# A change to a kernel

A Trainium2 kernel in raw Bass. Each change is traced through the code before it is run; then its result is given, and at the end why.

## The inputs

From the reference program:

~~~python
D_MODEL = 1024
BATCH = 1
SEQ = 256
DEPTH = 1
N_HEADS = 8
N_KV_HEADS = 2
HEAD_DIM = 64
WINDOW = 128
BLOCK = 128
ATTN_Q = N_HEADS * HEAD_DIM
ATTN_KV = N_KV_HEADS * HEAD_DIM
N_BUCKETS = 32
MAX_EXACT = N_BUCKETS // 2
MAX_DISTANCE = 128
GM_WIDTH = 512
GM_GROUPS = 4
GM_GROUP_DIM = GM_WIDTH // GM_GROUPS
GM_CHUNK = 128
IN_WIDTH = ATTN_Q + 2 * ATTN_KV + 2 * GM_WIDTH + 2 * D_MODEL
N_GROUPS = 4
EXPERTS_PER_GROUP = 8
N_EXPERTS = N_GROUPS * EXPERTS_PER_GROUP
TOP_K = 2
D_EXPERT = 512
MOE_BLOCK = 128
EPS = 1e-6
NEG = -1e30
DEPTH_2 = 2
CHUNK = 64
CONV_CH = 512
CONV_WIDTH = 3
GLA_HEADS = 4
GLA_DK = 64
GLA_DV = 128
GLA_KW = GLA_HEADS * GLA_DK
GLA_VW = GLA_HEADS * GLA_DV
GATE_RANK = 16
GATE_NORMALIZER = 16.0
GATE_LOG_MIN = -1.0
MIX_WIDTH = CONV_CH + GLA_VW
IN_WIDTH_2 = 3 * CONV_CH + 2 * GLA_KW + 2 * GLA_VW + GATE_RANK
D_FF = 2816
N_EXPERTS_2 = 8
D_FF_EXPERT = 2816
N_DENSE = (DEPTH_2 + 1) // 2
N_MOE = DEPTH_2 // 2
LN_EPS = 1e-5
RMS_EPS = 1e-6
def setup_inputs(seed=0):
    out = dict(first_inputs(seed))
    for name, value in second_inputs(seed + 1).items():
        if name != "x":
            out[name + "_2"] = value
    return out
def setup_inputs(seed=0):
    import zlib
    import numpy as np
    out = dict(_drawn_inputs(seed))
    spreads = {}
    factors = {'sinks': 4.456,
     'gm_ln_g': 3.038,
     'gm_ln_b': 2.764,
     'b_router_g': 8.0,
     'b_router_e': 3.885,
     'gk_b_2': 7.548,
     'gla_norm_w_2': 5.591}
    for name, (base, spread) in spreads.items():
        noise = np.random.default_rng([zlib.crc32(name.encode()), seed]).standard_normal(out[name].shape)
        drawn = base * np.exp(spread * noise) if base else spread * noise
        out[name] = jnp.asarray(drawn.astype(out[name].dtype))
    for name, factor in factors.items():
        out[name] = (out[name] * factor).astype(out[name].dtype)
    return out
~~~

## The kernel

This version passes the check below. Parts that the changes do not touch are left out, as marked.

~~~python
from contextlib import ExitStack
import math
import numpy as np
import concourse.bass as bass
from concourse import mybir
F32 = mybir.dt.float32
I32 = mybir.dt.int32
ALU = mybir.AluOpType
ACT = mybir.ActivationFunctionType
AX = mybir.AxisListType.X
P = 128
HALF = 64
D = 1024
KD = D // P
T = 256
TT = T // P
CH = 512
SLOTS = 6
SLOT = KD * CH
FU = 256
# ... lines 21 to 28 left out
NE1 = NG * EG
F1 = 512
NE2 = 8
# ... lines 32 to 39 stand in the diff
SIDE2 = (0, 1, 2, 3, 0, 1, 2, 3, 0)
GH, DK, DV, CK = 4, 64, 128, 64
GK_DIV, GK_MIN = 16.0, -1.0
ALPHA = 4.0 ** 0.25
SH1, SC1, G1, SH2, SC2, G2 = range(6)
SQ, SK, SV, SGU, SGV, SGA, SGB = 0, 512, 640, 768, 1280, 1792, 2816
# ... lines 46 to 52 left out
class Count:
    def __init__(self, sem):
        self.sem, self.n = sem, 0
class Ring:
    def __init__(self):
        self.seq, self.loads = 0, [0] * SLOTS
    def take(self, dmas):
        i, s = self.seq, self.seq % SLOTS
        self.seq += 1
        self.loads[s] += 16 * dmas
        return s, self.loads[s], (i - SLOTS + 1 if i >= SLOTS else None)
    def loop(self, n, body):
        base, loads = self.seq, list(self.loads)
        per = 16 * (body // SLOTS)
        self.seq += n * body
        self.loads = [v + per * n for v in self.loads]
        def at(r, j):
            s = (base + j) % SLOTS
            return s, r * per + (loads[s] + 16 * (j // SLOTS + 1)), r * body + (base + j - SLOTS + 1)
        return at
def build(nc, a, out):
    with ExitStack() as ctx:
        def sb(name, shape, dt=F32):
            return ctx.enter_context(nc.sbuf_tensor(name, shape, dt))
        def sem(name):
            return ctx.enter_context(nc.semaphore(name))
        ring = sb("ring", [P, SLOTS, SLOT])
# ... lines 80 to 103 left out
        stat = sb("stat", [P, 128])
# ... lines 105 to 108 left out
        combine = sb("combine", [P, TT, NE1 + EPG1])
        slot_of = sb("slot_of", [P, TT, NE1 + EPG1])
        chosen_by = sb("chosen_by", [P, TT, NE1])
        fits = sb("fits", [P, 2], I32)
        iota = sb("iota", [P, SL])
# ... lines 114 to 172 left out
        silu_g = view(0, 2, 2 * T)
        hid = view(1024, 2, 4 * T)
        h_tok = view(3072, TT, D)
        xT = view(5120, KD, SL)
        y_slot = view(6144, D)
        pick = view(7168, TT, SL)
        pickw = view(7424, TT, SL)
        pickT = view(7680, TT, P)
        yT = view(7936, KD, CAP2)
        ada_w = view(3072, 2, KD, CH)
        ada_part = view(11264, 2, CH)
# ... lines 184 to 189 stand in the diff
              for ph in ("moe1", "ffn", "moe2")]
        ada_step, ada_cols, cleared = (sem(s) for s in ("ada_step", "ada_cols", "cleared"))
        ada_full = [sem(f"ada_full{i}") for i in range(2)]
        got_x, got_vec, got_pos, got_spatial, got_router, got_rows = (
            sem(s) for s in ("got_x", "got_vec", "got_pos", "got_spatial", "got_router", "got_rows"))
        got_layer, got_gains = sem("got_layer"), sem("got_gains")
        stored = sem("stored")
        consts_step, first_consts, bias_started, consts_ready = (
            sem(s) for s in ("consts_step", "first_consts", "bias_started", "consts_ready"))
        dist_ready, bias_pool, pool_step = sem("dist_ready"), sem("bias_pool"), sem("pool_step")
        act_step = sem("act_step")
# ... lines 201 to 204 left out
        S = {s: Count(sem(s)) for s in names}
        H = {s: c.sem for s, c in S.items()}
        silu_c, exps_done, sink_exp, gk_e, gk_l, router_exp = (
            sem(s) for s in ("silu_c", "exps_done", "sink_exp", "gk_e", "gk_l", "router_exp"))
        block = ctx.enter_context(nc.Block())
        def chunk_k(w, c0, c1):
            return w.rearrange("(k p) n -> p k n", p=P)[:, :, c0:c1]
        def slot(s, kt, cols):
            return ring[:, s, 0:kt * cols].rearrange("p (k n) -> p k n", k=kt)
# ... lines 214 to 223 stand in the diff
        A_MIX = [A_FIRST + 12 * layer for layer in range(2)]
        W_OUT_CUTS = [(0, 512), (512, 1024)]
        @block.sync
        def _(sp):
            r = Ring()
            def load(parts):
                s, _, free = r.take(len(parts))
                if free is not None:
                    sp.wait_ge(ring_free, free)
# ... lines 233 to 238 left out
            def load_chunks(w, c0, c1):
                for c in range(c0, c1):
                    load([chunk_k(w, c * CH, (c + 1) * CH)])
            def load_ada2(c0, c1):
                load_chunks(a["ada_w_2"][0], c0, c1)
            def load_at(at, i, j, src):
                s, _, free = at(i, j)
                kt, n = src.shape[1], src.shape[2]
# ... lines 247 to 255 stand in the diff
            sp.wait_ge(got_spatial, 32)
            load_chunks(a["w_ada"][0], 1, 4)
            w = a["w_in"][0]
            s, _, free = r.take(8)
            assert free is None
# ... lines 261 to 287 left out
            for layer in range(2):
# ... lines 289 to 292 left out
                if layer == 0:
# ... lines 294 to 296 left out
                    def load_chunk(c):
                        if c < 2:
                            sp.wait_ge(H["mix_ready"], 2)
                        else:
                            sp.wait_ge(ada_step, KD * (c - 1))
                        sp.dma_start(ada_w[:, c % 2, :, :], chunk_k(a["ada_w_2"][1], c * CH, (c + 1) * CH))\
                          .then_inc(ada_full[c % 2], 16)
                    for u, n in enumerate(W2):
# ... lines 305 to 308 left out
                            load_chunk(2 * u - 2)
                            load_chunk(2 * u - 1)
# ... lines 311 to 325 stand in the diff
        @block.gpsimd
        def _(pool):
# ... lines 328 to 417 left out
        def _(act):
# ... lines 419 to 438 left out
            act.activation(csT[:, 1, :], colA[:, 72:80], ACT.Silu).then_inc(silu_c, 1)
# ... lines 440 to 495 left out
            def dense_silu(q, i, per):
                for j in range(per):
                    act.wait_ge(q["gate_full"], i * per + (j + 1))
                    act.activation(silu_g[:, j % 2, :], ps[:, 4, :], ACT.Silu).then_inc(q["silu_done"], 1)
            def slot_silu(q, i, per, j, n):
                act.wait_ge(q["gate_full"], i * per + (j + 1))
                act.activation(silu_g[:, j % 2, 0:n], ps[:, 6, 0:n], ACT.Silu).then_inc(q["silu_done"], 1)
            def first_experts():
# ... lines 504 to 506 left out
                with act.If(flag == 1):
                    with act.Fori(0, NE1 // 2) as i:
                        for a_ in range(2):
                            slot_silu(q, i, 2, a_, F1 // P * CAP1)
                with act.Else():
                    with act.Fori(0, NE1 // 2) as i:
                        dense_silu(q, i, 2 * F1 // FU)
            def second_experts():
                q = PH[2]
                act.wait_ge(H["fits_ready"], 2)
# ... lines 517 to 524 stand in the diff
            def tokens():
                for t in range(TT):
                    for half in range(2):
# ... lines 528 to 538 left out
            for layer in range(2):
# ... lines 540 to 552 left out
                for t in range(TT):
                    bank = group()
                    act.activation(sg_tok[:, t, :], ps[:, bank, :], ACT.Silu).then_inc(a_free, 1)
# ... lines 556 to 571 left out
        def _(dve):
            nv, nf = [0], [0]
            def step(ins, name="dve_step", wait=True):
                c = S[name]
                c.n += 1
                ins.then_inc(c.sem, 1)
                if wait:
                    dve.wait_ge(c.sem, c.n)
# ... lines 580 to 891 left out
            def slots(layer, ne, cap, extra):
# ... lines 893 to 896 left out
                else:
                    step(dve.memset(ps[:, 4:6, 0:4 * CAP2], 0.0), wait=False)
                b = group()
                step(dve.memset(slot_of[:, :, ne:ne + extra], -1.0), wait=False)
                step(dve.memset(combine[:, :, ne:ne + extra], 0.0))
                place = slot_of[:, :, 0:ne]
# ... lines 903 to 911 left out
            def ada_sums(c):
# ... lines 913 to 915 left out
                part = ada_part[:, c % 2, :]
                for k in range(KD):
# ... lines 918 to 920 left out
                    else:
                        ins = dve.scalar_tensor_tensor(out=part, in0=src, scalar=csT[:, 1, k:k + 1],
                                                       in1=part, op0=ALU.mult, op1=ALU.add)
                    ins.then_inc(ada_step, 1)
                    dve.wait_ge(ada_step, KD * c + k + 1)
            def dense_product(q, i, per, j, unit, h):
                dve.wait_ge(q["silu_done"], i * per + (j + 1))
                dve.wait_ge(q["up_full"], i * per + (j + 1))
# ... lines 929 to 935 stand in the diff
                        ins = dve.scalar_tensor_tensor(out=dst, in0=ps[:, 2 * t + half, :], scalar=weight(t),
                                                       in1=dst, op0=ALU.mult, op1=ALU.add)
                ins.then_inc(q["y_free"], 1)
                dve.wait_ge(q["y_free"], e + 1)
            def weight_of(e):
                return lambda t: combine[:, t, bass.ds(e, 1)]
# ... lines 942 to 944 left out
            def side_free(q, banks, ins, i, k):
                ins.then_inc(q["side_free"], 1)
                dve.wait_ge(q["side_free"], i * len(banks) + (len(banks) + k + 1))
            def build_picks(q, g, epg, cap):
                for a_ in range(epg):
                    for t in range(TT):
                        place = slot_of[:, t, bass.ds(g * epg + a_, 1)]
                        weight = combine[:, t, bass.ds(g * epg + a_, 1)]
                        dve.tensor_scalar(pickw[:, t, a_ * cap:(a_ + 1) * cap], iota[:, 0:cap], place, weight,
                                          ALU.is_equal, ALU.mult)
                        ins = dve.tensor_scalar(pick[:, t, a_ * cap:(a_ + 1) * cap], iota[:, 0:cap], place, None,
                                                ALU.is_equal)
                ins.then_inc(q["pick_ready"], 1)
            def dispatched(q, banks, i, k, width):
                for c in range(2):
                    b = side(q, banks, i, k + c)
                    side_free(q, banks, dve.tensor_copy(xT[:, 4 * c:4 * c + 4, 0:width],
                                                        ps[:, b, 0:4 * width].rearrange("p (a b) -> p a b", a=4)), i, k + c)
# ... lines 963 to 972 left out
            def slot_product(q, i, per, j, n):
                dve.wait_ge(q["silu_done"], i * per + (j + 1))
                dve.wait_ge(q["up_full"], i * per + (j + 1))
                dve.tensor_tensor(hid[:, j % 2, 0:n], silu_g[:, j % 2, 0:n], ps[:, 7, 0:n], ALU.mult)\
                   .then_inc(q["hid_ready"], 1)
            def first_slots(q, cap):
                width = EPG1 * cap
                build_picks(q, 0, EPG1, cap)
                dve.memset(stat[:, 126:127], 0.0).then_inc(q["side_free"], 5)
                dispatched(q, SIDE1, -1, 5, width)
                dve.memset(stat[:, 127:128], 0.0).then_inc(q["y_free"], 1)
                with dve.Fori(0, NE1 // 2) as i:
# ... lines 985 to 990 left out
                    dve.wait_ge(ring_free, i * 6 + (MOE1_SEQ + 6))
                    for half in range(2):
                        ins = dve.tensor_copy(y_slot[0:width, half * CH:(half + 1) * CH], ps[0:width, 4 + half, :])
                    ins.then_inc(q["y_free"], 1)
                combined(q, SIDE1, NE1 // 2, 0)
            def first_all(q):
                per = 2 * F1 // FU
                with dve.Fori(0, NE1 // 2) as i:
# ... lines 999 to 1026 stand in the diff
                    ins.then_inc(q["y_free"], 1)
                    dve.wait_ge(q["y_free"], i * 2 + 2)
                    dve.memset(ps[:, 4:6, 0:4 * cap], 0.0).then_inc(q["y_free"], 1)
                slotted(NE2)
                combined(q, SIDE2, NE2, 2)
            def second_all(q):
# ... lines 1033 to 1039 stand in the diff
                    first_slots(PH[0], CAP1)
                with dve.Else():
                    first_all(PH[0])
# ... lines 1043 to 1060 left out
            for layer in range(2):
# ... lines 1062 to 1174 left out
                if layer == 0:
# ... lines 1176 to 1183 left out
                    for t in range(TT):
                        for half in range(2):
                            dve.wait_ge(PH[1]["y_full"], 2 * t + half + 1)
# ... lines 1187 to 1190 left out
                    dve.memset(stat[:, 122:123], 0.0).then_inc(PH[1]["y_free"], 1)
                else:
# ... lines 1193 to 1216 left out
                    layer_norm(D, x, LN_EPS)
                    gain_x()
                    step(dve.memset(stat[:, 121:122], 0.0), "x_ready")
        @block.tensor
        def _(pe):
# ... lines 1222 to 1244 stand in the diff
                nv[0] += 1
                return (nv[0] - 1) % 4
# ... lines 1247 to 1251 left out
            def take(dmas=1):
                s, full, _ = r.take(dmas)
                pe.wait_ge(ring_full[s], full)
                return s
# ... lines 1256 to 1300 left out
            def feature_major(w, rhs, tiles, bank, cols=lambda f: f * P, kt=KD, m=P):
                for i, f in enumerate(tiles):
                    for k in range(kt):
                        last = mm(ps[0:m, bank, i * T:(i + 1) * T], w[:, k, cols(f):cols(f) + m], rhs(k),
                                         start=(k == 0), stop=(k == kt - 1))
                return last
# ... lines 1307 to 1311 left out
            def h_rhs(k):
# ... lines 1313 to 1324 left out
            for g in range(2):
                feature_major(slot(s, KD, CH), h_rhs, (2 * g, 2 * g + 1), gv_()).then_inc(v_full, 1)
# ... lines 1327 to 1334 left out
            for g in range(2):
                feature_major(slot(s, KD, CH), h_rhs, (2 * g, 2 * g + 1), ga_()).then_inc(a_full, 1)
            free()
            s = take()
            for t in range(TT):
                token_major(h_lhs, slot(s, KD, CH), t, 0, CH, ga_()).then_inc(a_full, 1)
            free()
            for part in range(2):
                ada_chunks(0, 4)
                for c in range(2):
                    s = take()
                    for g in range(2):
                        feature_major(slot(s, KD, CH), h_rhs, (2 * g, 2 * g + 1), ga_()).then_inc(a_full, 1)
# ... lines 1348 to 1371 left out
            for g in range(4):
                feature_major(slot(s, 4, D), lambda k: guT[:, k, :], (2 * g, 2 * g + 1), gv_(), kt=4).then_inc(v_full, 1)
# ... lines 1374 to 1396 left out
            for g in range(4):
                feature_major(slot(s, 4, D), lambda k: yaT[:, k, :], (2 * g, 2 * g + 1), gv_(), kt=4).then_inc(v_full, 1)
# ... lines 1399 to 1412 left out
            def router(w, n):
                bank = gv_()
                for t in range(TT):
# ... lines 1416 to 1440 stand in the diff
                    last = mm(ps[:, 6, 4 * c + f:4 * c + f + 1], ada_part[:, c % 2, f * P:(f + 1) * P], ones[:, 0:1],
                              start=True, stop=True)
                last.then_inc(ada_cols, 1)
            def full_at(at, i, j):
                s, full, _ = at(i, j)
                pe.wait_ge(ring_full[s], full)
                return s
            def first_all(q, at):
                per = 2 * F1 // FU
# ... lines 1450 to 1470 stand in the diff
                used = same[-1] + n if same else max(j for j in range(k, n) if banks[j] == banks[k])
                pe.wait_ge(q["side_free"], i * n + (used + 1))
                return banks[k]
            def dispatch(q, banks, i, k, picks, width):
                pe.wait_ge(q["pick_ready"], picks)
                for c in range(2):
                    bank = side(q, banks, i, k + c)
                    for kt in range(4):
                        for t in range(TT):
                            last = mm(ps[:, bank, kt * width:(kt + 1) * width],
                                      h_tok[:, t, (4 * c + kt) * P:(4 * c + kt + 1) * P], pick[:, t, 0:width],
                                      start=(t == 0), stop=(t == TT - 1))
                    last.then_inc(q["side_full"], 1)
            def first_dispatch(q, banks, k, width):
                pe.wait_ge(q["pick_ready"], 1)
# ... lines 1486 to 1492 left out
            def combine_(q, banks, i, k, width):
                for c in range(4):
                    t, half = c // 2, c % 2
                    mm(ps[:, side(q, banks, i, k + c), :], pickT[0:width, t, :], y_slot[0:width, half * CH:(half + 1) * CH],
                       start=True, stop=True).then_inc(q["side_full"], 1)
            def weights_turned(q, banks, i, k, width):
                bank = side(q, banks, i, k)
                for t in range(TT):
                    last = tr(ps[0:width, bank, t * P:(t + 1) * P], pickw[:, t, 0:width], ident[:, :])
                last.then_inc(q["side_full"], 1)
# ... lines 1503 to 1510 left out
            def gate_in(q, s, n, i, per, j, cap, at):
                if j:
                    pe.wait_ge(q["silu_done"], i * per + j)
                by_halves(s, n, 6, cap, at).then_inc(q["gate_full"], 1)
                free()
            def up_in(q, s, n, i, per, j, cap, at):
                if j:
                    pe.wait_ge(q["hid_ready"], i * per + j)
                by_halves(s, n, 7, cap, at).then_inc(q["up_full"], 1)
            def first_slots(q, at, cap):
                width, kf = EPG1 * cap, F1 // P
                first_dispatch(q, SIDE1, 5, width)
                with pe.Fori(0, NE1 // 2) as i:
                    pe.wait_ge(q["side_free"], i * 7 + 7)
                    gate_in(q, full_at(at, i, 0), F1, i, 2, 0, cap, 0)
                    up_in(q, full_at(at, i, 1), F1, i, 2, 0, cap, 0)
                    pe.wait_ge(q["y_free"], i + 1)
# ... lines 1528 to 1535 left out
                    pe.wait_ge(q["hid_ready"], i * 2 + 2)
                    for half in range(2):
                        for f in range(kf):
                            for a_ in range(2):
                                last = mm(ps[a_ * cap:(a_ + 1) * cap, 4 + half, :], hid[:, a_, f * cap:(f + 1) * cap],
                                          slot(rows[a_], kf, D)[:, f, half * CH:(half + 1) * CH],
                                          start=(f == 0), stop=(f == kf - 1))
                    last.then_inc(ring_free, 2)
# ... lines 1544 to 1562 stand in the diff
                        bank = side(q, SIDE2, i, half)
                        for j in range(4):
# ... lines 1565 to 1587 stand in the diff
                pe.wait_ge(q["side_free"], 9 * (NE2 + 1) + 6)
            def settled():
                assert not owed[0]
                pe.wait_ge(v_free, nv[0])
                pe.wait_ge(a_free, na[0])
            def first_experts():
                assert r.seq == MOE1_SEQ
                at = r.loop(NE1 // 2, 6)
                settled()
                flag = pe.value_load(fits[0:1, 0:1], min_val=0, max_val=1)
                with pe.If(flag == 1):
                    first_slots(PH[0], at, CAP1)
                with pe.Else():
# ... lines 1601 to 1613 stand in the diff
                        bank = ga_()
                        for j in range(4):
                            last = tr(ps[:, bank, j * P:(j + 1) * P], hT[:, 4 * half + j, t * P:(t + 1) * P], ident[:, :])
# ... lines 1617 to 1630 left out
            for layer in range(2):
# ... lines 1632 to 1634 left out
                feature_major(glow_w, h_rhs, (0,), gv_(), cols=lambda f: 0, m=16).then_inc(v_full, 1)
                def features():
                    s = take()
                    for g in range(2):
                        feature_major(slot(s, KD, CH), h_rhs, (2 * g, 2 * g + 1), gv_()).then_inc(v_full, 1)
# ... lines 1640 to 1642 left out
                for g in range(2):
                    feature_major(w, h_rhs, (2 * g, 2 * g + 1), gv_()).then_inc(v_full, 1)
# ... lines 1645 to 1667 left out
                for t in range(TT):
                    token_major(h_lhs, slot(s, KD, CH), t, 0, CH, gv_()).then_inc(v_full, 1)
# ... lines 1670 to 1691 left out
                for par in range(2):
                    base, bank = DK * par, gv_()
                    for t in range(TT):
                        for f in range(2):
                            at = (2 * t + f) * P
                            hd = 2 * f + par
                            last = mm(ps[:, bank, at:at + DV], scT[:, par, 2 * t + f, :],
                                      v2[:, t, hd * DV:(hd + 1) * DV], start=True, stop=False,
                                      skip_group_check=True)
                            for c in (2 * t, 2 * t + 1):
# ... lines 1702 to 1704 left out
                                last = mm(ps[ob:ob + CK, bank, at:at + DV],
                                          q2T[base:base + DK, f, c * CK:(c + 1) * CK],
                                          state[base:base + DK, c - 1, f, :], start=False, stop=True,
                                          skip_group_check=True)
                    last.then_inc(v_full, 1)
                s = take()
                for t in range(TT):
                    token_major(h_lhs, slot(s, KD, CH), t, 0, CH, ga_()).then_inc(a_full, 1)
# ... lines 1713 to 1735 left out
                if layer == 0:
# ... lines 1737 to 1739 left out
                    assert r.seq == FFN_SEQ
                    last_u = len(W2) - 1
                    before = [(), (0,), (2,), (4, 5), (6, 7), (8, 9)]
                    behind = [(), (1,), (3,), (), (), (10,)]
                    for u, n in enumerate(W2):
# ... lines 1745 to 1755 stand in the diff
                        for half in range(2):
                            for u in (last_u - 1, last_u):
                                kf = W2[u] // P
                                for f in range(kf):
                                    last = mm(ps[:, 2 * t + half, :], hid[:, u % 2, f * T + t * P:f * T + (t + 1) * P],
                                              slot(rows[u % 2], kf, D)[:, f, half * CH:(half + 1) * CH],
                                              start=False, stop=(u == last_u and f == kf - 1))
                            last.then_inc(PH[1]["y_full"], 1)
                    free(2)
                    ada_columns(11)
                    pe.wait_ge(PH[1]["y_free"], 1)
# ... lines 1767 to 1791 left out
~~~

## The check

Each version is built for the chip and then run in the instruction-level simulator with its race detector on. The run must end, and the outputs must be finite and agree with the reference within bounds. A version can fail by a data race, a semaphore race, a deadlock, NaN or inf, wrong values, a read of memory that it has not written, or a refusal by the build. The simulator fills memory that was never written with NaN and refuses most reads of bytes that still belong to an earlier tile.

## Change 1, to the kernel above

~~~diff
--- before.py
+++ after.py
@@ -32,8 +32,12 @@
 F2 = 2816
 W2 = [min(CH, F2 - c) for c in range(0, F2, CH)]
 S2 = F2 // FU
+UNITS = F2 // CH
+TAIL = F2 - UNITS * CH
+PIECES = 4
+FREES = 2 * PIECES + 1
 SL = 128
-CAP1, CAP2 = 64, 96
+CAP1, CAP2 = 64, 80
 EPG1, EPG2 = SL // CAP1, SL // CAP2
 ADA_CHUNKS = 6 * D // CH
 SIDE1 = (0, 1, 2, 3, 0, 1, 2)
@@ -184,6 +188,11 @@
         ps = ctx.enter_context(nc.psum_tensor("ps", [P, 8, CH], F32))
         ring_full = [sem(f"ring_full{i}") for i in range(SLOTS)]
         ring_free = sem("ring_free")
+        gate_piece = [sem(f"gate_piece{i}") for i in range(PIECES)]
+        up_block = sem("up_block")
+        down_piece = [sem(f"down_piece{i}") for i in range(PIECES)]
+        tail_full = {n: sem(f"tail_{n}") for n in ("gate", "up", "down")}
+        unit_free, tail_free = sem("unit_free"), sem("tail_free")
         v_full, v_free, a_full, a_free = sem("v_full"), sem("v_free"), sem("a_full"), sem("a_free")
         PH = [{n: sem(f"{n}_{ph}") for n in ("gate_full", "up_full", "silu_done", "hid_ready", "y_free", "y_full",
                                              "side_full", "side_free", "pick_ready")}
@@ -214,10 +223,13 @@
         MOE1_SEQ = ADA_CHUNKS + 8 + 4 + 10
         FFN_SEQ = MOE1_SEQ + 3 * NE1 + 2 + 8
         MOE2_SEQ = FFN_SEQ + 3 * len(W2) + 8
-        def gate_at(u):
-            return 3 * u - 1 if u else 0
-        def down_at(u):
-            return min(3 * u + 4, 3 * len(W2) - 1)
+        def moe2_slot(j):
+            return (MOE2_SEQ + j) % SLOTS
+        gate_w, up_w = slot(moe2_slot(0), KD, CH), slot(moe2_slot(1), KD, CH)
+        down_w = slot(moe2_slot(2), CH // P, D)
+        tail_gate_w = ring[:, moe2_slot(3), 0:KD * TAIL].rearrange("p (k n) -> p k n", k=KD)
+        tail_up_w = ring[:, moe2_slot(3), KD * TAIL:2 * KD * TAIL].rearrange("p (k n) -> p k n", k=KD)
+        tail_down_w = slot(moe2_slot(4), TAIL // P, D)
         C_IN2 = [(1536, 2048), (0, 512), (2048, 2560), (512, 1024), (1024, 1536), (2560, 3072)]
         A_FIRST = 2 + 12 + 2 + 4
         A_HT = [16, A_FIRST + 24]
@@ -247,9 +259,9 @@
                 sp.wait_ge(ring_free, free)
                 sp.dma_start(slot(s, kt, n), src).then_inc(ring_full[s], 16)
             def expert_cols(w, e, c0, n):
-                return w[bass.ds(e, 1), :, c0:c0 + n].rearrange("o (k p) n -> p (o k) n", p=P)
+                return w[bass.ds(e, 1), :, bass.ds(c0, n)].rearrange("o (k p) n -> p (o k) n", p=P)
             def expert_rows(w, e, c0, n):
-                return w[bass.ds(e, 1), c0:c0 + n, :].rearrange("o (k p) n -> p (o k) n", p=P)
+                return w[bass.ds(e, 1), bass.ds(c0, n), :].rearrange("o (k p) n -> p (o k) n", p=P)
             load_chunks(a["w_ada"][0], 0, 1)
             sp.wait_ge(got_vec, 112)
             sp.wait_ge(got_pos, 64)
@@ -311,15 +323,41 @@
                     load_ffn_down(len(W2) - 1)
                     load_chunk(10)
                     load_chunk(11)
-            at = r.loop(NE2, 3 * len(W2))
-            with sp.Fori(0, NE2) as e:
-                for u, n in enumerate(W2):
-                    load_at(at, e, gate_at(u), expert_cols(a["moe_w_gate_2"][0], e, u * CH, n))
-                    load_at(at, e, gate_at(u) + 1, expert_cols(a["moe_w_up_2"][0], e, u * CH, n))
-                    if u:
-                        load_at(at, e, down_at(u - 1), expert_rows(a["moe_w_down_2"][0], e, (u - 1) * CH, W2[u - 1]))
-                u = len(W2) - 1
-                load_at(at, e, down_at(u), expert_rows(a["moe_w_down_2"][0], e, u * CH, W2[u]))
+            assert r.seq == MOE2_SEQ
+            wg, wu, wd = a["moe_w_gate_2"][0], a["moe_w_up_2"][0], a["moe_w_down_2"][0]
+            KP = KD // PIECES
+            def load_unit(e, c0, waits):
+                gate, up, down = expert_cols(wg, e, c0, CH), expert_cols(wu, e, c0, CH), expert_rows(wd, e, c0, CH)
+                for p in range(PIECES):
+                    sp.wait_ge(*waits(p))
+                    sp.dma_start(gate_w[:, KP * p:KP * (p + 1), :], gate[:, KP * p:KP * (p + 1), :])\
+                      .then_inc(gate_piece[p], 16)
+                sp.wait_ge(*waits(PIECES))
+                for p in range(PIECES):
+                    sp.dma_start(up_w[:, KP * p:KP * (p + 1), :], up[:, KP * p:KP * (p + 1), :])\
+                      .then_inc(up_block, 16)
+                for f in range(PIECES):
+                    sp.wait_ge(*waits(PIECES + 1 + f))
+                    sp.dma_start(down_w[:, f:f + 1, :], down[:, f:f + 1, :]).then_inc(down_piece[f], 16)
+            def load_tail(e, waits):
+                c0 = UNITS * CH
+                sp.wait_ge(*waits[0])
+                sp.dma_start(tail_gate_w, expert_cols(wg, e, c0, TAIL)).then_inc(tail_full["gate"], 16)
+                sp.wait_ge(*waits[1])
+                sp.dma_start(tail_up_w, expert_cols(wu, e, c0, TAIL)).then_inc(tail_full["up"], 16)
+                sp.wait_ge(*waits[2])
+                sp.dma_start(tail_down_w, expert_rows(wd, e, c0, TAIL)).then_inc(tail_full["down"], 16)
+            first = MOE2_SEQ - SLOTS + 1
+            load_unit(0, 0, lambda j: (ring_free, first + max(0, j - PIECES + 1 if j <= PIECES else 2)))
+            load_tail(0, [(ring_free, first + 3), (ring_free, first + 3), (ring_free, first + 4)])
+            def more_units(e):
+                with sp.Fori(0, UNITS - 1) as u:
+                    load_unit(e, u * CH + CH, lambda j: (unit_free, e * (FREES * UNITS) + u * FREES + (j + 1)))
+            with sp.Fori(0, NE2 - 1) as e:
+                more_units(e)
+                load_tail(e + 1, [(tail_free, e * 2 + 1), (tail_free, e * 2 + 2), (PH[2]["y_full"], e + 1)])
+                load_unit(e + 1, 0, lambda j: (unit_free, e * (FREES * UNITS) + (FREES * (UNITS - 1) + j + 1)))
+            more_units(NE2 - 1)
             sp.wait_ge(H["x_ready"], 1)
             sp.dma_start(out[0].rearrange("(t p) d -> p t d", p=P), x[:, :, :]).then_inc(stored, 16)
             sp.wait_ge(stored, 16)
@@ -517,8 +555,13 @@
                 flag = act.value_load(fits[0:1, 1:2], min_val=0, max_val=1)
                 with act.If(flag == 1):
                     with act.Fori(0, NE2) as i:
-                        for u, n in enumerate(W2):
-                            slot_silu(q, i, len(W2), u, n // P * CAP2)
+                        with act.Fori(0, UNITS) as u:
+                            act.wait_ge(q["gate_full"], i * (UNITS + 1) + u + 1)
+                            act.activation(silu_g[:, 0, 0:CH // P * CAP2], ps[:, 6, 0:CH // P * CAP2], ACT.Silu)\
+                               .then_inc(q["silu_done"], 1)
+                        act.wait_ge(q["gate_full"], i * (UNITS + 1) + (UNITS + 1))
+                        act.activation(silu_g[:, 0, 0:TAIL // P * CAP2], ps[:, 6, 0:TAIL // P * CAP2], ACT.Silu)\
+                           .then_inc(q["silu_done"], 1)
                 with act.Else():
                     with act.Fori(0, NE2) as i:
                         dense_silu(q, i, S2)
@@ -929,7 +972,7 @@
                 dve.tensor_tensor(hid[:, unit % 2, h * 2 * T:(h + 1) * 2 * T], silu_g[:, j % 2, :], ps[:, 5, :], ALU.mult)\
                    .then_inc(q["hid_ready"], 1)
             def dense_sum(q, downs, e, weight):
-                dve.wait_ge(ring_free, downs)
+                dve.wait_ge(*downs)
                 for t in range(TT):
                     for half in range(2):
                         dst = tok[:, t, half * CH:(half + 1) * CH]
@@ -999,28 +1042,47 @@
                     for j in range(per):
                         dense_product(q, i, per, j, j // 2, j % 2)
                     for a_ in range(2):
-                        dense_sum(q, i * 6 + (MOE1_SEQ + 5 + a_), i * 2 + a_, weight_of(i * 2 + a_))
+                        dense_sum(q, (ring_free, i * 6 + (MOE1_SEQ + 5 + a_)), i * 2 + a_, weight_of(i * 2 + a_))
             def second_slots(q, cap):
-                units = len(W2)
-                build_picks(q, 0, 1, cap)
-                dve.memset(stat[:, 126:127], 0.0).then_inc(q["side_free"], 7)
-                dispatched(q, SIDE2, -1, 7, cap)
-                dve.memset(stat[:, 127:128], 0.0).then_inc(q["y_free"], 1)
+                halves = 2 * UNITS + 1
+                def place_of(g):
+                    return [slot_of[:, t, bass.ds(g, 1)] for t in range(TT)]
+                def build_pick(g):
+                    for t, place in enumerate(place_of(g)):
+                        ins = dve.tensor_scalar(pick[:, t, 0:cap], iota[:, 0:cap], place, None, ALU.is_equal)
+                    ins.then_inc(q["pick_ready"], 1)
+                def build_pickw(g):
+                    for t, place in enumerate(place_of(g)):
+                        ins = dve.tensor_scalar(pickw[:, t, 0:cap], iota[:, 0:cap], place, combine[:, t, bass.ds(g, 1)],
+                                                ALU.is_equal, ALU.mult)
+                    ins.then_inc(q["pick_ready"], 1)
+                def product(unit, part, c0, n):
+                    dve.wait_ge(q["silu_done"], unit)
+                    dve.wait_ge(q["up_full"], part)
+                    dve.tensor_tensor(hid[:, 0, c0:c0 + n], silu_g[:, 0, c0:c0 + n], ps[:, 7, c0:c0 + n], ALU.mult)\
+                       .then_inc(q["hid_ready"], 1)
                 def slotted(i):
                     for half in range(2):
                         b = side(q, SIDE2, i, half)
                         side_free(q, SIDE2, dve.tensor_copy(y_slot[0:cap, half * CH:(half + 1) * CH], ps[0:cap, b, :]),
                                   i, half)
+                build_pick(0)
+                build_pickw(0)
+                dve.memset(stat[:, 126:127], 0.0).then_inc(q["side_free"], 7)
+                dispatched(q, SIDE2, -1, 7, cap)
+                dve.memset(stat[:, 127:128], 0.0).then_inc(q["y_free"], 1)
                 with dve.Fori(0, NE2) as i:
+                    build_pick(i + 1)
+                    with dve.Fori(0, UNITS) as u:
+                        for h in range(2):
+                            product(i * (UNITS + 1) + u + 1, i * halves + u * 2 + (h + 1), h * 2 * cap, 2 * cap)
                     slotted(i)
-                    slot_product(q, i, units, 0, W2[0] // P * cap)
+                    product(i * (UNITS + 1) + (UNITS + 1), i * halves + halves, 0, TAIL // P * cap)
                     combined(q, SIDE2, i, 2)
                     picked(q, SIDE2, i, 6, cap)
-                    build_picks(q, i + 1, 1, cap)
-                    for u in range(1, units):
-                        slot_product(q, i, units, u, W2[u] // P * cap)
+                    build_pickw(i + 1)
                     dispatched(q, SIDE2, i, 7, cap)
-                    dve.wait_ge(ring_free, i * (3 * units) + (MOE2_SEQ + 3 * units))
+                    dve.wait_ge(q["y_full"], i + 1)
                     for half in range(2):
                         ins = dve.tensor_copy(yT[:, 4 * half:4 * half + 4, :],
                                               ps[:, 4 + half, 0:4 * cap].rearrange("p (a b) -> p a b", a=4))
@@ -1033,7 +1095,7 @@
                 with dve.Fori(0, NE2) as i:
                     for j in range(S2):
                         dense_product(q, i, S2, j, j // 2, j % 2)
-                    dense_sum(q, i * (3 * len(W2)) + (MOE2_SEQ + 3 * len(W2)), i, weight_of(i))
+                    dense_sum(q, (q["y_full"], i + 1), i, weight_of(i))
             def first_experts():
                 flag = dve.value_load(fits[0:1, 0:1], min_val=0, max_val=1)
                 with dve.If(flag == 1):
@@ -1222,23 +1284,24 @@
             r = Ring()
             nv, na = [0], [0]
             owed = [0]
+            owed_to = [ring_free]
             def mm(*args, **kw):
                 ins = pe.matmul(*args, **kw)
                 if owed[0]:
-                    ins.then_inc(ring_free, owed[0])
+                    ins.then_inc(owed_to[0], owed[0])
                     owed[0] = 0
                     return None
                 return ins
             def tr(*args):
                 ins = pe.transpose(*args)
                 if owed[0]:
-                    ins.then_inc(ring_free, owed[0])
+                    ins.then_inc(owed_to[0], owed[0])
                     owed[0] = 0
                     return None
                 return ins
-            def free(n=1):
+            def free(n=1, to=ring_free):
                 assert not owed[0]
-                owed[0] = n
+                owed[0], owed_to[0] = n, to
             def gv_():
                 if nv[0] >= 4:
                     pe.wait_ge(v_free, nv[0] - 3)
@@ -1416,25 +1479,24 @@
                     last = token_major(h_lhs, w, t, 0, n, bank, at=t * n)
                 last.then_inc(v_full, 1)
             router(w_router, 36)
-            def dense_in(q, gate_s, up_s, n, i, per, j):
+            def dense_in(q, gate, up, n, i, per, j):
                 for h in range(n // FU):
                     if j + h:
                         pe.wait_ge(q["silu_done"], i * per + (j + h))
-                    feature_major(slot(gate_s, KD, n), h_rhs, (2 * h, 2 * h + 1), 4).then_inc(q["gate_full"], 1)
+                    feature_major(gate, h_rhs, (2 * h, 2 * h + 1), 4).then_inc(q["gate_full"], 1)
                     if j + h:
                         pe.wait_ge(q["hid_ready"], i * per + (j + h))
-                    feature_major(slot(up_s, KD, n), h_rhs, (2 * h, 2 * h + 1), 5).then_inc(q["up_full"], 1)
-                free(2)
-            def dense_down(q, s, n, i, per, j, unit, opens, closes):
+                    feature_major(up, h_rhs, (2 * h, 2 * h + 1), 5).then_inc(q["up_full"], 1)
+            def dense_down(q, w, n, i, per, j, unit, opens, closes):
                 for h in range(n // FU):
                     pe.wait_ge(q["hid_ready"], i * per + (j + h + 1))
                     for t in range(TT):
                         for half in range(2):
                             for f in (2 * h, 2 * h + 1):
                                 last = mm(ps[:, 2 * t + half, :], hid[:, unit % 2, f * T + t * P:f * T + (t + 1) * P],
-                                          slot(s, n // P, D)[:, f, half * CH:(half + 1) * CH],
+                                          w[:, f, half * CH:(half + 1) * CH],
                                           start=(opens and f == 0), stop=(closes and f == n // P - 1))
-                last.then_inc(ring_free, 1)
+                return last
             def ada_columns(c):
                 pe.wait_ge(ada_step, KD * (c + 1))
                 for f in range(4):
@@ -1450,21 +1512,32 @@
                 with pe.Fori(0, NE1 // 2) as i:
                     for a_ in range(2):
                         gate_s = full_at(at, i, 2 * a_)
-                        dense_in(q, gate_s, full_at(at, i, 2 * a_ + 1), F1, i, per, 2 * a_)
-                    dense_down(q, full_at(at, i, 4), F1, i, per, 0, 0, True, True)
-                    s = full_at(at, i, 5)
+                        up_s = full_at(at, i, 2 * a_ + 1)
+                        dense_in(q, slot(gate_s, KD, F1), slot(up_s, KD, F1), F1, i, per, 2 * a_)
+                        free(2)
+                    w = slot(full_at(at, i, 4), F1 // P, D)
+                    dense_down(q, w, F1, i, per, 0, 0, True, True).then_inc(ring_free, 1)
+                    w = slot(full_at(at, i, 5), F1 // P, D)
                     pe.wait_ge(q["y_free"], i * 2 + 1)
-                    dense_down(q, s, F1, i, per, 2, 1, True, True)
+                    dense_down(q, w, F1, i, per, 2, 1, True, True).then_inc(ring_free, 1)
                 pe.wait_ge(q["y_free"], NE1)
-            def second_all(q, at):
-                last_u = len(W2) - 1
+            def unit_ready(sems, n, dmas=1):
+                for s in sems:
+                    pe.wait_ge(s, n * (16 * dmas) + 16 * dmas)
+            def second_all(q):
                 with pe.Fori(0, NE2) as i:
-                    for u, n in enumerate(W2):
-                        gate_s = full_at(at, i, gate_at(u))
-                        dense_in(q, gate_s, full_at(at, i, gate_at(u) + 1), n, i, S2, 2 * u)
-                        if u:
-                            dense_down(q, full_at(at, i, down_at(u - 1)), W2[u - 1], i, S2, 2 * u - 2, u - 1, u == 1, False)
-                    dense_down(q, full_at(at, i, down_at(last_u)), W2[last_u], i, S2, 2 * last_u, last_u, False, True)
+                    for u in range(UNITS):
+                        unit_ready(gate_piece, i * UNITS + u)
+                        unit_ready([up_block], i * UNITS + u, PIECES)
+                        dense_in(q, gate_w, up_w, CH, i, S2, 2 * u)
+                        free(PIECES + 1, unit_free)
+                        unit_ready(down_piece, i * UNITS + u)
+                        dense_down(q, down_w, CH, i, S2, 2 * u, u, u == 0, False).then_inc(unit_free, PIECES)
+                    unit_ready([tail_full["gate"], tail_full["up"]], i)
+                    dense_in(q, tail_gate_w, tail_up_w, TAIL, i, S2, 2 * UNITS)
+                    free(2, tail_free)
+                    unit_ready([tail_full["down"]], i)
+                    dense_down(q, tail_down_w, TAIL, i, S2, 2 * UNITS, UNITS, False, True).then_inc(q["y_full"], 1)
                 pe.wait_ge(q["y_free"], NE2)
             def side(q, banks, i, k):
                 n, same = len(banks), [j for j in range(k) if banks[j] == banks[k]]
@@ -1544,19 +1617,48 @@
                 pe.wait_ge(q["y_free"], NE1 // 2 + 1)
                 combine_(q, SIDE1, NE1 // 2, 0, width)
                 pe.wait_ge(q["side_free"], 7 * (NE1 // 2 + 1) + 4)
-            def second_slots(q, at, cap):
-                units = len(W2)
-                def down(i, u):
-                    s, kf = full_at(at, i, down_at(u)), W2[u] // P
-                    pe.wait_ge(q["hid_ready"], i * units + (u + 1))
+            def second_slots(q, cap):
+                halves = 2 * UNITS + 1
+                def by_rows(n, k):
+                    for f in range(CH // P):
+                        for c in range(2):
+                            last = mm(ps[c * HALF:(c + 1) * HALF, 6, f * cap:(f + 1) * cap],
+                                      gate_w[:, k, f * P + c * HALF:f * P + (c + 1) * HALF], xT[:, k, 0:cap],
+                                      start=(k == 0), stop=(k == KD - 1), skip_group_check=True)
+                    return last
+                def by_tiles(w, bank, tiles):
+                    for f in tiles:
+                        for k in range(KD):
+                            for c in range(2):
+                                last = mm(ps[c * HALF:(c + 1) * HALF, bank, f * cap:(f + 1) * cap],
+                                          w[:, k, f * P + c * HALF:f * P + (c + 1) * HALF], xT[:, k, 0:cap],
+                                          start=(k == 0), stop=(k == KD - 1))
+                    return last
+                def down(w, f, stop):
                     for dt in range(KD):
-                        for f in range(kf):
-                            for c in range(2):
-                                last = mm(ps[c * HALF:(c + 1) * HALF, 4 + dt // 4, (dt % 4) * cap:(dt % 4 + 1) * cap],
-                                          slot(s, kf, D)[:, f, dt * P + c * HALF:dt * P + (c + 1) * HALF],
-                                          hid[:, u % 2, f * cap:(f + 1) * cap], start=False,
-                                          stop=(u == units - 1 and f == kf - 1), skip_group_check=True)
-                    last.then_inc(ring_free, 1)
+                        for c in range(2):
+                            last = mm(ps[c * HALF:(c + 1) * HALF, 4 + dt // 4, (dt % 4) * cap:(dt % 4 + 1) * cap],
+                                      w[:, f, dt * P + c * HALF:dt * P + (c + 1) * HALF],
+                                      hid[:, 0, f * cap:(f + 1) * cap], start=False, stop=stop, skip_group_check=True)
+                    return last
+                def unit(i, u):
+                    n = i * UNITS + u
+                    for p in range(PIECES):
+                        unit_ready([gate_piece[p]], n)
+                        for k in range(KD // PIECES * p, KD // PIECES * (p + 1)):
+                            last = by_rows(n, k)
+                        last.then_inc(unit_free if p < PIECES - 1 else q["gate_full"], 1)
+                    free(1, unit_free)
+                    unit_ready([up_block], n, PIECES)
+                    for h in range(2):
+                        by_tiles(up_w, 7, (2 * h, 2 * h + 1)).then_inc(q["up_full"], 1)
+                    free(1, unit_free)
+                    pe.wait_ge(q["y_free"], i * 2 + 1)
+                    for f in range(PIECES):
+                        unit_ready([down_piece[f]], n)
+                        if f % 2 == 0:
+                            pe.wait_ge(q["hid_ready"], i * halves + u * 2 + (f // 2 + 1))
+                        down(down_w, f, False).then_inc(unit_free, 1)
                 def turned(i):
                     pe.wait_ge(q["y_free"], i * 2 + 1)
                     for half in range(2):
@@ -1565,23 +1667,27 @@
                             last = tr(ps[0:cap, bank, j * P:(j + 1) * P], yT[:, 4 * half + j, :], ident[:, :])
                         last.then_inc(q["side_full"], 1)
                 first_dispatch(q, SIDE2, 7, cap)
-                for i in range(NE2):
+                with pe.Fori(0, NE2) as i:
                     pe.wait_ge(q["side_free"], i * 9 + 9)
-                    for u, n in enumerate(W2):
-                        gate_in(q, full_at(at, i, gate_at(u)), n, i, units, u, cap, 0)
-                        if u == 0:
-                            turned(i)
-                        up_in(q, full_at(at, i, gate_at(u) + 1), n, i, units, u, cap, 0)
-                        if u == 0:
-                            pe.wait_ge(q["side_free"], i * 9 + 11)
-                            combine_(q, SIDE2, i, 2, cap)
-                            free()
-                            weights_turned(q, SIDE2, i, 6, cap)
-                        else:
-                            free()
-                            down(i, u - 1)
-                    dispatch(q, SIDE2, i, 7, i + 2, cap)
-                    down(i, units - 1)
+                    with pe.Fori(0, UNITS) as u:
+                        unit(i, u)
+                    unit_ready([tail_full["gate"]], i)
+                    by_tiles(tail_gate_w, 6, range(TAIL // P)).then_inc(q["gate_full"], 1)
+                    free(1, tail_free)
+                    turned(i)
+                    unit_ready([tail_full["up"]], i)
+                    by_tiles(tail_up_w, 7, range(TAIL // P)).then_inc(q["up_full"], 1)
+                    pe.wait_ge(q["side_free"], i * 9 + 11)
+                    combine_(q, SIDE2, i, 2, cap)
+                    free(1, tail_free)
+                    pe.wait_ge(q["pick_ready"], i * 2 + 2)
+                    weights_turned(q, SIDE2, i, 6, cap)
+                    dispatch(q, SIDE2, i, 7, i * 2 + 3, cap)
+                    unit_ready([tail_full["down"]], i)
+                    pe.wait_ge(q["hid_ready"], i * halves + halves)
+                    for f in range(TAIL // P):
+                        last = down(tail_down_w, f, f == TAIL // P - 1)
+                    last.then_inc(q["y_full"], 1)
                 turned(NE2)
                 pe.wait_ge(q["side_free"], 9 * NE2 + 11)
                 combine_(q, SIDE2, NE2, 2, cap)
@@ -1601,13 +1707,12 @@
                     first_all(PH[0], at)
             def second_experts():
                 assert r.seq == MOE2_SEQ
-                at = r.loop(NE2, 3 * len(W2))
                 settled()
                 flag = pe.value_load(fits[0:1, 1:2], min_val=0, max_val=1)
                 with pe.If(flag == 1):
-                    second_slots(PH[2], at, CAP2)
+                    second_slots(PH[2], CAP2)
                 with pe.Else():
-                    second_all(PH[2], at)
+                    second_all(PH[2])
             def find_slots(layer, ne):
                 for t in range(TT):
                     for half in range(2):
@@ -1745,11 +1850,13 @@
                         for c in before[u]:
                             ada_columns(c)
                         gate_s = take()
-                        dense_in(PH[1], gate_s, take(), n, 0, S2, 2 * u)
+                        dense_in(PH[1], slot(gate_s, KD, n), slot(take(), KD, n), n, 0, S2, 2 * u)
+                        free(2)
                         for c in behind[u]:
                             ada_columns(c)
                         if 0 < u < last_u:
-                            dense_down(PH[1], take(), W2[u - 1], 0, S2, 2 * u - 2, u - 1, u == 1, False)
+                            w = slot(take(), W2[u - 1] // P, D)
+                            dense_down(PH[1], w, W2[u - 1], 0, S2, 2 * u - 2, u - 1, u == 1, False).then_inc(ring_free, 1)
                     rows = [take(), take()]
                     pe.wait_ge(PH[1]["hid_ready"], S2)
                     for t in range(TT):
~~~

### Trace

**Step 1. Hunks in order.**
- Constants: `UNITS = 5`, `TAIL = 256`, `PIECES = 4`, `FREES = 9`. `CAP2` goes from 96 to 80, and `EPG2 = 128 // 80 = 1` as before.
- New semaphores: `gate_piece[4]`, `up_block`, `down_piece[4]`, `tail_full`, `unit_free`, `tail_free`.
- Fixed ring slots for the second MoE: `gate_w`, `up_w`, `down_w`, and three tail views.
- SP: `load_unit`, `load_tail`, nested loops, `bass.ds` on columns.
- ACT: one SiLU per unit, always into `silu_g[:, 0]`, from bank 6.
- DVE: `build_pick`/`build_pickw` split; `product` over halves of bank 7; waits on `y_full`.
- PE: `free(n, to)`; dense helpers take views; `second_slots` rewritten with `by_rows`, `by_tiles`, `down`, `unit`.
- FFN callers adapted to the new dense helpers.

**Step 2. Slot space.** The tail gate and up views need 2 × 8 × 256 = 4096 elements, and `SLOT = KD * CH = 4096`, so they fill the slot `moe2_slot(3)` exactly. Tail down is 2 × 1024. The five slots `moe2_slot(0..4)` are distinct modulo 6. `yT` shrinks from 768 to 640 elements. No space grows.

**Step 3. First loads.** `first = MOE2_SEQ - 5`. Gate pieces wait for `first + 0`, up for `first + 1`, down for `first + 2`, tail gate and up for `first + 3`, tail down for `first + 4`. The old rule `i - SLOTS + 1` gives the same values for sequence numbers MOE2_SEQ to MOE2_SEQ + 4. They match.

**Step 4. Does `unit_free` count nine per unit at the right moments?** In `unit`, pieces 0 to 2 add 1 each (3). Piece 3 goes to `gate_full`, and `free(1, unit_free)` rides on the first up matmul (4). The second `free` rides on the first down matmul (5). Then `down(down_w, f, False).then_inc(unit_free, 1)` adds four (9). SP waits for j + 1: gate 1..4, up 5, down 6..9. The TensorE page of the Trainium skill says matmuls finish in program order, so a count on the next matmul covers the previous reads. At e=0, u=3 the wait for unit 4 is 27 + j + 1; at e=6 the next expert's is 270 + 36 + j + 1. These agree with n = 45e + 9u. The dense arm adds 5 + 4, also nine.

**Step 5. Can the four DMAs on `up_block` be confused?** PE waits for n·64 + 64, the full count of four 16s. The next unit's four are issued only after `unit_free` shows PE past this unit's up matmuls. The partial-count hazard of the DMA page therefore has no overlap to work on. Each gate and down piece has its own semaphore.

**Step 6. Picks and side banks.** `pick_ready` starts at 2; trip i adds one before its units (2i+3) and one at `build_pickw` (2i+4). PE asks for 1, then 2i+2 and 2i+3. Overwriting `pick` at the start of trip i follows `dispatched` of the earlier dispatch. `side_free` begins 7 + 2 = 9 and gains 2 + 4 + 1 + 2 = 9 per trip, matching `i * 9 + 9`.

**Step 7. Single buffers `silu_g[:, 0]` and `hid[:, 0]`.** Does ACT overwrite `silu_g` while DVE multiplies? Unit u+1's `gate_full` follows PE's wait on both `hid_ready` counts of unit u, and each comes from a finished product. For i=0, u=1 those counts are 1 and 2; with `halves = 11` the tail's is 11, and trip 1 starts at 12. `hid` of unit u+1 is written after `up_full` of u+1, which follows `down(u)` on PE. Bank 6 is likewise rewritten only after its SiLU. `silu_g` and bank 6 are closed by the `hid_ready` waits, `hid` by the `up_full` wait.

**Step 8. Deadlock?** SP loads the tail of e+1 after all units of e, waiting for `tail_free` 2e+1, 2e+2 and `y_full` e+1, which need only trip e's own loads. DVE reaches `slotted(i)` after ten products and waits there for PE's `turned(i)`. No cycle appears; `owed` is consumed before each later `free`.

**Step 9. Bank 7 in halves.** PE runs `by_tiles(up_w, 7, (2 * h, 2 * h + 1)).then_inc(q["up_full"], 1)` for h=0 (columns 0..159), then at once h=1 (columns 160..319). DVE's `product` for h=0 waits `up_full >= 1` and reads `ps[:, 7, 0:160]`. No wait holds the h=1 matmuls back from that read. Bytes are disjoint, but the PSUM page says that TensorE writing and VectorE reading one bank and quadrant collide, even on disjoint columns. This is an unordered bank conflict on the chip; h=1 is 2 × 8 × 2 = 32 matmuls, long enough for the read to fall inside. Whether the race detector works by bank or by bytes is not shown by printed lines.

**Step 10. Written bits in `by_rows`.** The loop has k outside and f inside: `for f in range(CH // P): for c in range(2): ... start=(k == 0), stop=(k == KD - 1), skip_group_check=True`. Outputs are bank 6, columns 80f..80f+79, partitions 64c..64c+63.
- k=0, f=0, c=0: `start` clears bits of the whole bank on quadrants 0 and 1, then sets columns 0..79.
- k=0, f=1, c=0: `start` clears the same whole region, so the bits of columns 0..79 go.
- After f=3, only columns 240..319 carry bits; c=1 does the same on quadrants 2 and 3.
- k=1, f=0: no `start`, bit clear, so it overwrites the k=0 partial sum. The same happens for f=1 and f=2. f=3 accumulates.
- k=2..7: all bits are set, all accumulate.

So three quarters of every unit's gate columns lose the first 128 of 1024 contraction rows. Does the flag `skip_group_check` repair it? It only silences a check. `by_tiles` keeps k inside f, so each sum finishes before the next `start`; the tail and up are right. `down` uses the zeroed banks 4 and 5 with `start=False`, so it too is right.

**Step 11. Effect.** Five units of each expert give gate values missing an eighth of their sum on 384 of 512 features. SiLU, the product and the down projection carry this into every routed token. The numbers stay finite. The path runs if `fits` holds for 80 tokens per expert; the lines setting `fits` are left out. With a TOP_K of 2 the mean load would be 256·2/8 = 64, so the slot path is likely.

**Step 12. Weighing.** The gate sum loses terms on every schedule, and the simulator follows the written-bits. The bank 7 overlap is the rival, met earlier in the run if the detector judges whole banks. Counts, loads and buffers otherwise close. The forecast is finite but wrong outputs from the interleaved `start` groups in bank 6.

Verdict before the run: it gives wrong values (chance of passing: 10 in 100).

### Result

The version failed with a data race.

~~~text
PsumBankConflict: PSUM bank conflict (core 0): DVE READ(ps) and the earlier PE WRITE(ps) both use PSUM bank 7, partitions 0-31, and nothing orders them: the earlier instruction is PE instruction #8040 and engine DVE is only synchronized with PE instructions through #8029.
Prior Instruction I-7954 :  PE Matmult out=[dt.float32@ps_set+3744:[[4096, 64], [1, 80]]] in=[dt.float32@arena_set+5760:[[13824, 128], [1, 80]], dt.float32@ring_set+23296:[[24576, 128], [1, 64]]] start_tensor_calc=False stop_tensor_calc=False tile_size=(128, 64) tile_position=(0, 0) 
Current Instruction I-3400 : DVE TensorTensor wait:S[up_full_moe2]>=R[DVE_tmp_3397] out=[dt.float32@arena_set+1024:[[13824, 128], [1, 160]]] in=[dt.float32@arena_set:[[13824, 128], [1, 160]], dt.float32@ps_set+3584:[[4096, 128], [1, 160]]] op=AluOpType.mult  update:S[hid_ready_moe2]++1
~~~

## Trying a fix

Step 9 found this fault. PE's half `h=1` writes `ps_set+3744`, bank 7 from column 160, while DVE reads `ps_set+3584`; DVE knows PE only through #8029, before #8040. The patch also mends step 10's repeated `start` in `by_rows`, which this message would hide.

~~~diff
--- before.py
+++ after.py
@@ -1625,5 +1625,5 @@
                             last = mm(ps[c * HALF:(c + 1) * HALF, 6, f * cap:(f + 1) * cap],
                                       gate_w[:, k, f * P + c * HALF:f * P + (c + 1) * HALF], xT[:, k, 0:cap],
-                                      start=(k == 0), stop=(k == KD - 1), skip_group_check=True)
+                                      start=(k == 0 and f == 0), stop=(k == KD - 1), skip_group_check=True)
                     return last
                 def by_tiles(w, bank, tiles):
@@ -1651,6 +1651,5 @@
                     free(1, unit_free)
                     unit_ready([up_block], n, PIECES)
-                    for h in range(2):
-                        by_tiles(up_w, 7, (2 * h, 2 * h + 1)).then_inc(q["up_full"], 1)
+                    by_tiles(up_w, 7, range(CH // P)).then_inc(q["up_full"], 2)
                     free(1, unit_free)
                     pe.wait_ge(q["y_free"], i * 2 + 1)
~~~

Both `up_full` counts now come with the last bank 7 matmul, so neither product reads beside a write; ten per five units plus the tail still make `halves = 11`. In bank 6 each half of the partitions is cleared once, at `k=0, f=0`; later tiles find clear bits, overwrite, then accumulate. No space changes and no wait cycle appears. The remaining risk is another fault in the nested loops that the first one hid. Chance of passing: 80 in 100.

The patched version passed the check.

The run confirms that the bank 7 conflict is gone and that outputs agree with the reference; the patched version was not run on a chip. The patch cures the race by counting `up_full` after both halves. It gives up the overlap of the first product with the `h=1` matmuls; writing that half to bank 3, drained by the `i * 9 + 9` wait, and reading it there should keep it. The `start` hunk was not tested alone.

## Why change 1 failed

By the PSUM page of the Trainium skill, a TensorE write and a VectorE read of one bank and quadrant collide even on disjoint columns. Before the change one `up_full` count followed a unit's whole up product, and `up_in` waited for `hid_ready` before it wrote bank 7 again. On a chip, where the accesses overlap, that page reports a collision error and wrong read data.

The trace in hindsight. Step 9 found this very race, with the right bank, lines and 32 matmuls. Step 12 then ranked it second. The weak link is the weight given to step 9's close: "Whether the race detector works by bank or by bytes is not shown by printed lines". That is true of the printed lines, but the check names a data race among its failures, and the PSUM page sets the rule by bank. Step 12 also set a fault seen only when outputs are compared above one that stops the run in the middle.

Step 10's finding is a second fault by the written-bits rule, and its effect alone was not run. The patched version does not have it: `start=(k == 0 and f == 0)` clears once per unit for each 64-partition half.

Step 7 has a wrong number: by `i * halves + u * 2 + (f // 2 + 1)` the `hid_ready` counts for i=0, u=1 are 3 and 4, and 1 and 2 are those of unit 0. Its conclusion stands.

Step 11 called the slot path likely; the 160-column DVE read on `up_full_moe2` confirms it.

To carry over. When a PSUM product is split so that a reader may start after its first part, check that the parts lie in different banks or in different quadrants of one bank, or that the later part waits for the read or the reader for the whole product, since unordered accesses to disjoint columns of one bank and quadrant still conflict. Rank a race that stops the run ahead of wrong values found at its end.
